# A change to a kernel

A Trainium2 kernel in raw Bass. Each change is traced through the code before it is run; then its result is given, and at the end why.

## The inputs

From the reference program:

~~~python
D_MODEL = 1024
BATCH = 1
SEQ = 256
DEPTH = 2
N_A_LAYERS = DEPTH // 2
N_B_LAYERS = DEPTH - N_A_LAYERS
RMS_EPS = 1e-6
GATED_NORM_EPS = 1e-5
SSM_EXPAND = 2
SSM_D_INNER = SSM_EXPAND * D_MODEL
SSM_HEAD_DIM = 64
SSM_N_HEADS = SSM_D_INNER // SSM_HEAD_DIM
SSM_N_GROUPS = 8
SSM_D_STATE = 128
SSM_CONV = 4
SSM_CHUNK = 128
SSM_CONV_DIM = SSM_D_INNER + 2 * SSM_N_GROUPS * SSM_D_STATE
SSM_IN_DIM = SSM_D_INNER + SSM_CONV_DIM + SSM_N_HEADS
ATT_PATTERNS = ((128, 1), (512, 4), (2048, 16))
ATT_N_GROUPS = len(ATT_PATTERNS)
ATT_HEAD_DIM = 128
ATT_HEADS_PER_GROUP = 8
ATT_KV_HEADS_PER_GROUP = 2
ATT_Q_DIM = ATT_N_GROUPS * ATT_HEADS_PER_GROUP * ATT_HEAD_DIM
ATT_KV_DIM = ATT_N_GROUPS * ATT_KV_HEADS_PER_GROUP * ATT_HEAD_DIM
ATT_OUT_DIM = ATT_HEADS_PER_GROUP * ATT_HEAD_DIM
ROPE_DIM = ATT_HEAD_DIM // 4
ROPE_THETA = 500000.0
FFN_DIM = 2816
FFN_CONV = 3
CHUNK = 64
RET_HEADS = 4
RET_QK_DIM = 256
RET_V_DIM = 512
RET_QK_W = RET_HEADS * RET_QK_DIM
def setup_inputs(seed=0):
    out = dict(first_inputs(seed))
    for name, value in second_inputs(seed + 1).items():
        if name != "x":
            out[name + "_2"] = value
    return out
def setup_inputs(seed=0):
    import zlib
    import numpy as np
    out = dict(_drawn_inputs(seed))
    spreads = {}
    factors = {'ssm_conv_b': 2.733,
     'ssm_d': 5.885,
     'ssm_norm': 3.941,
     'kv_norm': 8.0,
     'b_norm': 8.0,
     'ffn_norm': 3.376,
     'b_gate_2': 8.0,
     'ret_gn_g_2': 6.129,
     'conv_ln_g_2': 5.001,
     'conv_ln_b_2': 5.593,
     'b_conv_out_2': 3.33,
     'norm_xattn_g_2': 8.0,
     'norm_mem_g_2': 8.0,
     'norm_ffn_g_2': 2.776,
     'ffn_dw_b_2': 4.089,
     'norm_final_g_2': 2.842}
    for name, (base, spread) in spreads.items():
        noise = np.random.default_rng([zlib.crc32(name.encode()), seed]).standard_normal(out[name].shape)
        drawn = base * np.exp(spread * noise) if base else spread * noise
        out[name] = __import__('jax').numpy.asarray(drawn.astype(out[name].dtype))
    for name, factor in factors.items():
        out[name] = (out[name] * factor).astype(out[name].dtype)
    return out
~~~

## The kernel

This version passes the check below. Parts that the changes do not touch are left out, as marked.

~~~python
from contextlib import ExitStack, contextmanager
import numpy as np
import concourse.bass as bass
import concourse.mybir as mybir
F32 = mybir.dt.float32
F32R = mybir.dt.float32r
I32 = mybir.dt.int32
ACT = mybir.ActivationFunctionType
ALU = mybir.AluOpType
AX_X = mybir.AxisListType.X
P = 128
T = 256
TT = T // P
D = 1024
DC = D // P
# ... lines 16 to 18 left out
GROUPS_S = 8
SSM_TAPS = 4
FFN = 2816
FC = FFN // P
FFN_TAPS = 3
# ... lines 24 to 37 left out
HALF_TURN = float(np.nextafter(np.float32(np.pi), np.float32(0)))
WIDE = 2048
NARROW = (FC // 2) * P
RAW = 5
HI = 3
# ... lines 43 to 48 stand in the diff
    s += [("up_a", "feat", DC, FC, 0), ("down", "pair", FC // 2, 16, DC)]
    s += [("att_k", "feat", DC, 3, 0), ("att_v", "tok", DC, 3, DC), ("att_q", "feat", DC, 12, 2 * DC)]
    s += [("att_o", "feat", DC, 4, 0)]
    s += [("up_a", "feat", DC, FC, 0), ("down", "pair", FC // 2, 16, DC)]
    for _ in range(LAYERS2):
# ... lines 54 to 58 left out
        s += [("up_b", "feat", DC, FC, 0), ("down", "pair", FC // 2, 16, DC)]
    return s
class Seg:
    def __init__(self, name, kind, nk, units, chunk0, base, at):
        self.name, self.kind, self.nk, self.units, self.chunk0 = name, kind, nk, units, chunk0
        self.base, self.at = base, at
        self.size = NARROW if kind == "pair" else WIDE
def plan():
    segs, base, rows = [], 0, {WIDE: 0, NARROW: 0}
    for name, kind, nk, units, chunk0 in segments():
        s = Seg(name, kind, nk, units, chunk0, base, 0)
        s.at = rows[s.size]
# ... lines 71 to 75 left out
    for s in segs:
        s.peel = s.units
        n, first = 0, s.base + s.peel
# ... lines 79 to 94 left out
    at, where = 0, {}
# ... lines 96 to 99 left out
class Engine:
    def __init__(self, eng, order=None):
        self.eng, self.order = eng, order
        self.seen, self.turn, self.steps = {}, None, {}
    def value(self, sem, more=0):
        n = self.seen.get(sem, 0) + more
        return n if self.turn is None else self.turn * self.steps.get(sem, 0) + n
    def wait(self, sem, n=1):
        self.seen[sem] = self.seen.get(sem, 0) + n
        self.eng.wait_ge(sem, self.value(sem))
    def passed(self, sem, n):
        self.seen[sem] = self.seen.get(sem, 0) + n
    def mark(self, ins):
        self.seen[self.order] = self.seen.get(self.order, 0) + 1
        ins.then_inc(self.order, 1)
# ... lines 115 to 117 left out
    def loop(self, turns, steps):
        before = dict(self.seen)
# ... lines 120 to 122 left out
        self.turn, self.steps = None, {}
        for sem, n in self.seen.items():
            grown = n - before.get(sem, 0)
            assert grown == steps.get(sem, 0), (sem, grown, steps.get(sem))
            self.seen[sem] = before.get(sem, 0) + turns * grown
    def sweep(self, seg, body, steps=None):
        for u in range(seg.peel):
            body(u, u)
        first = seg.peel
# ... lines 132 to 138 left out
def build(nc, dram):
# ... lines 140 to 144 left out
    with ExitStack() as ctx:
# ... lines 146 to 149 left out
        def sem(name):
            return ctx.enter_context(nc.semaphore(name))
# ... lines 152 to 156 left out
        in_both = sb("in_both", [P, IN_CHUNKS, 2, T], F32R)
        in_hi, in_lo = in_both[:, :, 0], in_both[:, :, 1]
# ... lines 159 to 171 left out
        def view(at, *shape):
            n = int(np.prod(shape))
            assert at + n <= ARENA, (at, n, ARENA)
            v = arena[:, at:at + n]
            names = "abcd"[:len(shape)]
            if len(shape) > 1:
                v = v.rearrange(f"p ({' '.join(names)}) -> p {' '.join(names)}",
                                **{k: s for k, s in zip(names[1:], shape[1:])})
            return v
# ... lines 181 to 194 left out
        xw = view(10688, 4, HEAD_S)
        b_tok = view(10944, P)
        seg_m = [view(at, TT, 4, P) for at in (11072, 12096)]
        prev = view(13120, T)
        e_off = [view(at, T) for at in (13376, 13632, 9568)]
# ... lines 200 to 205 stand in the diff
        a_p = [view(9216, ATT_G * P), view(9600, ATT_G * T)]
        a_pt = view(10368, 2, 3 * ATT_G, P)
        rope_t = [view(at, 2, T)[0:2 * ROPE] for at in (9216, 9728, 10240, 12672)]
        a_s = [view(13184, ATT_G * P), view(13568, ATT_G * T)]
        qk = view(0, RH, 4, T)
        ret_y = view(0, 16, T)
        rv_tok = view(4096, TT, RH * RV)
        gate = view(4096, 16, T)
# ... lines 214 to 239 left out
        acc = [bank(f"acc{i}") for i in range(4)]
# ... lines 241 to 244 left out
        unit_done = sem("unit_done")
        acc_free = sem("acc_free")
# ... lines 247 to 249 left out
        v_order, a_order, p_order = sem("v_order"), sem("a_order"), sem("p_order")
# ... lines 251 to 257 left out
        early_v = sem("early_v")
# ... lines 259 to 261 left out
        inh_ready = sem("inh_ready")
        in_ready = sem("in_ready")
        hid_ready = sem("hid_ready")
        gin_ready = sem("gin_ready")
        conv_ready = sem("conv_ready")
        silu_ready = sem("silu_ready")
# ... lines 268 to 311 left out
        rs_v = sem("rs_v")
        ro_mm = sem("ro_mm")
        ro_a = sem("ro_a")
        v_mid = sem("v_mid")
        rstd_a = sem("rstd_a")
# ... lines 317 to 322 stand in the diff
        ln_v = sem("ln_v")
        ln_a = sem("ln_a")
        lnv_mm = sem("lnv_mm")
        lns_a = sem("lns_a")
        lnn_v = sem("lnn_v")
# ... lines 328 to 338 left out
        def walk():
            left = list(segs)
            def take(name):
                s = left.pop(0)
                assert s.name == name, (s.name, name)
                return s
            take.base = lambda: left[0].base
            take.next = lambda: left[0]
            return take
        n = NORM_PIECES
        pieces = [("norm", n), ("groups", GROUPS_S), ("norm", n), ("hid", FC)]
        pieces += [("norms", 2 * n), ("heads", ATT_H), ("norm", n), ("hid", FC)]
        pieces += LAYERS2 * [("norm", n), ("ret", 8), ("memory", n), ("conv", 2), ("mix", 4), ("xheads", XH),
                             ("norm", n), ("hid", FC)]
        piece, made, count = {}, {}, {"all": 0, "vector": 0, "pool": 0}
        for name, n in pieces:
            maker = "pool" if name in ("groups", "hid", "ret", "mix") else "vector"
            piece.setdefault(name, []).append(count["all"])
            made.setdefault(name, []).append(count[maker])
            count["all"] += n
# ... lines 359 to 364 stand in the diff
            return [acc[g % 4][:, m * T:(m + 1) * T] for m in range(2)]
        def scaled_units(nth):
            return EARLY * (nth + 1 - (nth > 4) - (nth > 7))
        def unit_bank(seg, j):
            return acc[(seg.base + j) % (2 if seg.name == "att_q" else 4)]
        def slots(first, n):
            at = first % IN_CHUNKS
            return slice(at, at + n)
        def wide_banks(g):
            first = g - g % 2
            return [acc[(first + m) % 4][:] for m in range(2)]
        def wcol(name, off=0):
            return cols[:, bass.ds(off + col[name], 1)]
# ... lines 378 to 381 left out
        def stages(*first_stack, second):
            for stage in first_stack:
                stage()
            for l in range(LAYERS2):
                for stage in second(l):
# ... lines 387 to 394 left out
        def _(sp):
# ... lines 396 to 426 left out
            def load(seg):
                src = dram["wide"] if seg.size == WIDE else dram["narrow"]
                def body(u, j):
# ... lines 430 to 434 left out
                    sp.wait_ge(unit_done, u + (seg.base - RAW + 1))
# ... lines 436 to 447 left out
            for s in segs:
# ... lines 449 to 454 left out
                if s.name == "gates":
                    sp.wait_ge(gin_ready, made["ret"][layer] + 8)
# ... lines 457 to 463 left out
        def _(pe):
            E = Engine(pe)
            take = walk()
            mm, transpose = nc.tensor.matmul, nc.tensor.transpose
            def parts(name, nth, n, each, low, per=1, first=0):
                high, made_low = piece[name][nth] + first, made[name][nth] + first
                return [(range(each * p, each * (p + 1)), high + per * (p + 1), low, made_low + per * (p + 1)) for p in range(n)]
            def units(name, second_half=None, after=None, needs=None, bank=None, within=None, early=None, early_at=0, stats=None, wide_tail=False):
                seg = take(name)
                wide = seg.kind == "tok_pair"
                nk, tiles = seg.nk, (2 if seg.kind in ("feat", "tok") or wide else 1)
                pair = seg.kind == "pair"
                halves = pair or wide
                def body(u, j):
# ... lines 478 to 481 left out
                    if pair and j % 2:
                        pe.wait_ge(gin_ready, second_half - 3)
                    if pair and j % 2 == 0:
                        pe.wait_ge(acc_free, u + (seg.base - 3))
                    if bank is not None:
                        pe.wait_ge(acc_free, u + seg.base)
# ... lines 488 to 493 stand in the diff
                    if seg.name == "att_q" and j >= 2:
                        pe.wait_ge(acc_free, g - 1)
                    own = acc[(seg.base + j // 2 % 2) % 4] if pair else unit_bank(seg, j) if bank is None else bank
                    outs = wide_banks(g) if wide else [own[:, m * T:(m + 1) * T] for m in range(tiles)]
                    def product(m, k, w, moving, start=False, stop=False):
                        first = early_at if early is not None and j < EARLY else seg.chunk0
                        if seg.name == "ssm_out" and k >= 14:
                            first -= 22
                        c = (first + k + (nk * (j % 2) if halves else 0)) % IN_CHUNKS
                        at = slice(m * P, (m + 1) * P)
# ... lines 504 to 510 stand in the diff
                                first = seg.chunk0 - (22 if seg.name == "ssm_out" and k >= 14 else 0)
                                c = first + k + (nk * (j % 2) if pair else 0)
                                ins = mm(own[:], hi[:, k, :], in_both[:, c].rearrange("p a l -> p (a l)"),
                                         start=k == 0 and begins, stop=k == nk - 1 and ends)
                            return ins
                        if begins and not ends:
                            both_parts(range(nk))
                        elif begins:
                            both_parts(range(1))
                        for k in range(nk):
                            if pair and j % 2 and k == nk - 3:
                                pe.wait_ge(gin_ready, second_half)
                            last = product(0, k, lo, in_hi)
                        if ends:
                            last = both_parts(range(1 if begins else 0, nk))
                    elif early == -1 and j == 0:
                        for m in range(tiles):
                            for k in range(nk):
                                if m == 0:
                                    if k == 0:
                                        pe.wait_ge(half_hi, 1)
                                    if k == nk // 2:
# ... lines 533 to 548 left out
                    elif early is not None and j < EARLY:
                        for m in range(tiles):
# ... lines 551 to 561 left out
                            if j == 1 and m == 0 and early == -1:
                                pe.wait_ge(sq_sum, 1)
                                mm(pA[:, 0:T], ones[:], sq[:, 0, :], start=True, stop=True).then_inc(ssum_ready, 1)
# ... lines 565 to 568 left out
                    elif needs and j == (0 if early is None else EARLY):
                        for m in range(tiles):
                            for chunks, high, _, _ in needs:
                                if m == 0:
                                    pe.wait_ge(inh_ready, high)
# ... lines 574 to 581 left out
                    else:
                        for m in range(tiles):
                            for k in range(nk):
                                if pair and j % 2 and k == nk - 3:
                                    pe.wait_ge(gin_ready, second_half)
# ... lines 587 to 591 left out
                    last.then_inc(unit_done, 1)
                    if after:
                        after(u, j)
                def groups(u, pieces):
# ... lines 596 to 600 left out
                    hi, lo = (w[:].rearrange("p (k n) -> p k n", k=nk) for w in weights(g))
                    for ready, signal in ((0, 1), (2, 3)):
                        for piece_of in pieces:
                            pe.wait_ge(inh_ready if ready == 0 else piece_of[2], piece_of[signal])
# ... lines 605 to 612 left out
                    if pieces[-1][0][-1] == nk - 1:
                        last.then_inc(unit_done, 1)
                return seg, body, groups
            def some_chunks(seg, u, ks, back, high, low, low_sem=in_ready):
# ... lines 617 to 621 left out
                hi, lo = (w[:].rearrange("p (k n) -> p k n", k=DC) for w in weights(g))
                pe.wait_ge(inh_ready, high)
# ... lines 624 to 631 left out
                if ks[-1] == DC - 1:
                    last.then_inc(unit_done, 1)
            def project(name, second_half=None, after=None, needs=None, **early):
                seg, body, _ = units(name, second_half, after, needs, **early)
                if seg.kind == "pair":
                    pe.wait_ge(acc_free, seg.base - 2)
                E.sweep(seg, body)
                return seg
            def norm_stats():
                E.wait(sum_ready, 1 + DC)
                mm(pA[:, 0:T], ones[:], ssum, start=True, stop=True).then_inc(ssum_ready, 1)
            def two_norm_stats():
                E.wait(sum_ready, 1 + DC)
                pe.wait_ge(twice_ready, 1)
                mm(pA[:, T:2 * T], ones[:], ssum2, start=True, stop=True)
                mm(pA[:, 0:T], ones[:], ssum, start=True, stop=True).then_inc(ssum_ready, 1)
            def ssd_first(g):
                pe.wait_ge(silu_ready, 2 * g + 2)
# ... lines 650 to 660 left out
            def ssd_second(g):
# ... lines 662 to 665 left out
                mm(pD[:, 0:T], b_tok, xw, start=True, stop=True).then_inc(st_mm, 1)
# ... lines 667 to 993 left out
        def _(dve):
            E = Engine(dve, v_order)
            take = walk()
            tt, ts, stt = nc.vector.tensor_tensor, nc.vector.tensor_scalar, nc.vector.scalar_tensor_tensor
            recip = nc.vector.reciprocal
            def split(u, seg, j):
                g = seg.base + j
                if isinstance(u, int) and g >= total:
                    return
                n = sizes[g]
                dve.wait_ge(hi_ready, u + (seg.base + 1))
                tt(w_lo[g % RAW][:, 0:n], raw[g % RAW][:, 0:n], w_hi[g % HI][:, 0:n], ALU.subtract).then_inc(lo_ready, 1)
            def scale_unit(seg, nth, u):
                dve.wait_ge(unit_done, seg.base + u + 1)
                bank = acc[(seg.base + u) % 4][:].rearrange("p (m l) -> p m l", m=2)
                tt(bank, bank, rstd[:].unsqueeze(1).broadcast_to([P, 2, T]), ALU.mult).then_inc(early_v, 1)
            def project(name, first=None, second=None, steps=None, last_first=False, between=False, nth=None, behind=0, at=6):
                seg = take(name)
                def body(u, j):
                    banks = banks_of(seg.base + j)
                    fixed = isinstance(u, int)
                    late = nth is not None and fixed and u < max(2, behind)
                    ahead = between or last_first and fixed and u == seg.units - 1
                    mine = not late and seg.base + j + 2 not in elsewhere
                    if mine and not ahead:
                        split(u + 2, seg, j + 2)
                    if nth is not None and fixed and u < EARLY:
                        if u >= 2 and not behind:
                            scale_unit(seg, nth, u)
                        dve.wait_ge(early_v, scaled_units(nth) + u + 1)
                    if first:
                        dve.wait_ge(unit_done, u + (seg.base + 1))
                        first(u, j, banks)
                    if late and behind:
                        if u == 1:
                            scale_unit(seg, nth, 2)
                        if u < 3:
                            split(u + 4, seg, j + 4)
                        elif u in (4, 5):
                            split(u + 3, seg, j + 3)
                        elif u == at:
                            split(9, seg, 9)
                    if mine and ahead:
                        split(u + 2, seg, j + 2)
                    if second:
                        second(u, j, banks)
                E.sweep(seg, body, steps)
                return seg
# ... lines 1042 to 1064 left out
            def residual(name, nth=None, gain=None, at=0, twice=False, beside=None, final=False):
# ... lines 1066 to 1107 left out
                def first(u, j, banks):
                    if kind == "pair":
                        if j % 2:
                            m = u // 2 if isinstance(u, int) else E.turn * 2 + j // 2
                            c = x[:, bass.ds(m, 1), :]
                            out = acc[(seg_base + j // 2 % 2) % 4]
                            added(c, out, side_by_side(name, j, last + 1)).then_inc(acc_free, 2)
                    elif kind == "deep":
                        c = x[:, bass.ds(u, 1), :]
                        added(c, acc[(seg_base + u) % 4], side_by_side(name, j, last + 1)).then_inc(acc_free, 1)
# ... lines 1118 to 1122 left out
                def second(u, j, banks):
                    if beside:
                        beside(u, j, banks)
                    if not (isinstance(u, int) and u == last):
                        sums_of(u, j)
# ... lines 1128 to 1142 left out
            def residual_pairs(name, nth, gain, at):
# ... lines 1144 to 1146 left out
                def add(u):
                    dve.wait_ge(unit_done, seg.base + u + 1)
                    bank = acc[(seg.base + u) % 4]
                    for m in range(2):
                        c = x[:, 2 * u + m, :]
                        ins = tt(c, bank[:, m * T:(m + 1) * T], c, ALU.add)
# ... lines 1153 to 1192 left out
            def scaled(name, src, r, out, signal, chunks=range(DC)):
                for c in chunks:
                    column = two_gain[:, c:c + 1] if name is None else wcol(name, c)
                    ins = stt(out=out[:, c, :], in0=src[:, c, :], scalar=column, in1=r[:], op0=ALU.mult, op1=ALU.mult)
# ... lines 1197 to 1216 left out
            def conv4(u):
# ... lines 1218 to 1220 left out
                for late in range(1, SSM_TAPS):
                    for m in range(2):
# ... lines 1223 to 1226 left out
                        ins = stt(out=o, in0=banks[m][:, 0:T - late], scalar=w, in1=o, op0=ALU.mult, op1=ALU.add)
# ... lines 1228 to 1283 left out
            def ssd_gate(g):
                dve.wait_ge(silu_ready, 17 + g)
                dve.wait_ge(y_ready, g + 1)
                y = xbc[:, 2 * g:2 * g + 2, :]
                tt(y, y, acc[g % 4][:].rearrange("p (c l) -> p c l", c=2), ALU.mult).then_inc(acc_free, 1)
# ... lines 1289 to 1295 left out
            def group_scaled(batch):
                y = xbc[:, 0:16]
                for i in range(4):
                    g = 4 * batch + i
                    dve.wait_ge(back_mm, g - g % 2 + 2)
                    for c in range(2):
                        ins = stt(out=y[:, 2 * g + c, :], in0=y[:, 2 * g + c, :], scalar=wcol("ssm_norm", 2 * g + c),
                                  in1=(pA, pB)[i // 2][:, i % 2 * T:(i % 2 + 1) * T], op0=ALU.mult, op1=ALU.mult)
                        E.mark(ins) if c == 0 else ins.then_inc(scaled_v, 1)
            def mamba():
# ... lines 1306 to 1314 left out
                for i in range(DC // 2):
                    dve.wait_ge(x_in[i], 16)
                    for c in (2 * i, 2 * i + 1):
                        ts(in_hi[:, DC + c, :], x[:, c, :], wcol("a_norm", c), None, ALU.mult).then_inc(early_hi, 1)
# ... lines 1319 to 1405 left out
                dve.wait_ge(inh_ready, piece["groups"][0] + GROUPS_S)
                tt(in_lo[:, 0:2, :], xbc[:, 14:16, :], in_hi[:, 0:2, :], ALU.subtract).then_inc(group_low, 1)
# ... lines 1408 to 1410 left out
            def taps3(out, bank, w, bias, last_to):
                def step(n):
                    if n == 0:
                        E.mark(ts(out, bank, w(2), None, ALU.mult) if bias is None else ts(out, bank, w(2), bias, ALU.mult, ALU.add))
                        return
                    o = out[:, n:T]
                    ins = stt(out=o, in0=bank[:, 0:T - n], scalar=w(2 - n), in1=o, op0=ALU.mult, op1=ALU.add)
                    E.mark(ins) if n == 1 else ins.then_inc(last_to, 1)
                return step
            def ffn_a(layer):
                def run():
                    nth = 2 * layer
# ... lines 1423 to 1425 left out
                    def first(u, j, banks):
                        r = j % 2
                        dve.wait_ge(gin_ready, u + (hid0 - 1))
                        a = taps3(f_g[:, r, :], banks[0], lambda t: wcol(conv, u * FFN_TAPS + t), None, conv_ready)
                        b = taps3(f_v[:, r, :], banks[1], lambda t: wcol(conv, u * FFN_TAPS + (FC * FFN_TAPS + t)), None, acc_free)
                        for n in range(FFN_TAPS):
                            if n:
                                E.settle(1)
                            a(n)
                            if n:
                                E.settle(2 - n)
                            b(n)
                    project(name, first, steps={v_order: 4}, nth=nth, behind=8)
                    E.passed(silu_ready, FC)
                    E.passed(inh_ready, FC)
# ... lines 1441 to 1443 left out
                    residual("down", nth + 1, "kv_norm", 0, twice=layer == 1, beside=angles if layer else memory_norm)
                    if layer:
                        stt(out=ssum2, in0=ssum, scalar=wcol("eps_rms"), in1=ssum2, op0=ALU.mult, op1=ALU.add
                            ).then_inc(twice_ready, 1)
                return run
            def ffn_b(l):
# ... lines 1450 to 1467 stand in the diff
                    else:
                        residual("down", final=True)
                return run
            def att_max(h, t):
                n = 2 * h + t
# ... lines 1473 to 1476 left out
                for i, b in enumerate(banks):
                    w = b.shape[-1]
                    ins = tt(a_s[t][:, at:at + w], b, att_masks[t][:, at:at + w], ALU.add)
                    at += w
                    E.mark(ins) if i < len(banks) - 1 else ins.then_inc(sc_read, 1)
# ... lines 1482 to 1487 left out
            def att_low(h):
                dve.wait_ge(inh_ready, piece["heads"][0] + h + 1)
                tt(in_lo[:, h, :], turn_z[:, 0:T], in_hi[:, h, :], ALU.subtract).then_inc(in_ready, 1)
# ... lines 1491 to 1498 left out
            def attention():
# ... lines 1500 to 1502 left out
                def queries(u, j, banks):
                    if j == 0:
                        dve.wait_ge(in_ready, made["norms"][0] + NORM_PIECES)
# ... lines 1506 to 1582 left out
            def glu(u, j, banks):
                E.wait(silu_ready)
                tt(c_pad[:, bass.ds(u, 1), CTAPS - 1:], banks[0].unsqueeze(1), glu_s[:, j % 2].unsqueeze(1), ALU.mult
                   ).then_inc(acc_free, 1)
            def conv_tap(l, tap, between=None):
                for c in range(DC):
# ... lines 1589 to 1595 left out
                    if isinstance(tap, int) and tap == 0:
                        ins = ts(cvo[:, c, :], src, w, wcol(f"dw_b{l}", c), ALU.mult, ALU.add)
                    else:
                        ins = stt(out=cvo[:, c, :], in0=src, scalar=w, in1=cvo[:, c, :], op0=ALU.mult, op1=ALU.add)
                    E.mark(ins) if c < DC - 1 else ins.then_inc(dw_v, 1)
# ... lines 1601 to 1610 left out
            def ret_gate(l, u):
# ... lines 1612 to 1614 left out
                for c in range(2):
                    ins = stt(out=ret_y[:, 2 * u + c, :], in0=pB[:, c * T:(c + 1) * T], scalar=wcol(f"ret_gain{l}", 2 * u + c),
                              in1=ret_s[:, u % 2, c, :], op0=ALU.mult, op1=ALU.mult)
                    E.mark(ins) if c == 0 else ins.then_inc(gated_v, 1)
            def ret_gated(l, u, banks):
                y, side = gate[:, u:u + 1, :], side_s[:, u % 2:u % 2 + 1, :]
# ... lines 1621 to 1623 left out
                tt(y, side, y, ALU.mult).then_inc(acc_free, 1)
            def mixer(l):
                def run():
# ... lines 1627 to 1632 left out
                    def between(u, j, banks):
                        glu(u, j, banks)
                        if l == 0 and j == 4:
                            E.wait(std_ready)
# ... lines 1637 to 1698 left out
                    def mixed(u, j, banks):
                        for m in range(2):
                            y = gate[:, bass.ds(u * 2 + (DC + m), 1), :]
                            ins = stt(out=y, in0=banks[m].unsqueeze(1), scalar=wcol(f"b_conv{l}", u * 2 + m), in1=y,
# ... lines 1703 to 1773 left out
        def _(act):
            E = Engine(act, a_order)
            take = walk()
            copy, fn = nc.scalar.copy, nc.scalar.activation
            def split(u, seg, j):
                g = seg.base + j
                if isinstance(u, int) and g >= total:
                    return
                n = sizes[g]
                turn = u // 4 if isinstance(u, int) else None
                act.wait_ge(raw_in[g % RAW], 16 * ((g // RAW) + 1) if turn is not None else E.turn * 16 + 16 * (g // RAW + 1))
                if g >= HI:
                    act.wait_ge(unit_done, u + (seg.base - HI + 1))
                copy(w_hi[g % HI][:, 0:n], raw[g % RAW][:, 0:n]).then_inc(hi_ready, 1)
            def project(name, use=None, steps=None, lag=0, nth=None, behind=0):
                seg = take(name)
                def used(u, j):
                    act.wait_ge(unit_done, u + (seg.base + 1))
                    if nth is not None and isinstance(u, int) and u < EARLY:
                        act.wait_ge(early_v, scaled_units(nth) + u + 1)
                    use(u, j, banks_of(seg.base + j))
                def body(u, j):
                    if nth is not None and isinstance(u, int) and u < max(2, behind):
                        if u >= 2:
                            split(u + 2, seg, j + 2)
                        if not behind:
                            used(u, j)
                            return
                        first = ((0, 0, 0, 1, 2, 4, 5, 7, 8), (0, 0, 0, 1, 2, 3, 4, 5, 7))[lag]
                        for late in range(first[u], first[u + 1]):
                            used(late, late)
                        return
                    if seg.base + j + 2 not in elsewhere:
                        split(u + 2, seg, j + 2)
                    if use and not (isinstance(u, int) and u < lag):
                        used(u - lag, j - lag)
                assert not lag or seg.peel
                E.sweep(seg, body, steps)
                for u in range(seg.units - lag, seg.units):
                    used(u, u)
                return seg
# ... lines 1815 to 1840 left out
            def residual(name, nth, gain, at):
                seg = take(name)
                def high(u):
                    act.wait_ge(acc_free, seg.base + u + 1)
                    for c in (2 * u, 2 * u + 1):
                        fn(in_hi[:, at + c, :], x[:, c, :], ACT.Copy, scale=wcol(gain, c)).then_inc(early_hi, 1)
# ... lines 1847 to 1884 left out
            def ssd_exp(g):
# ... lines 1886 to 1888 left out
                for t in range(TT):
                    for h in range(4):
                        row = seg_m[g % 2][:, t, h, :]
                        ins = fn(row, row, ACT.Exp, bias=cs[:, t, 4 * g + h:4 * g + h + 1])
                        E.mark(ins) if 4 * t + h < 7 else ins.then_inc(dec_a, 1)
            def ssd_state(g):
# ... lines 1895 to 1897 left out
                copy(prev, pD[:, 0:T]).then_inc(prev_a, 1)
# ... lines 1899 to 1901 left out
            def group_std(batch):
# ... lines 1903 to 1905 left out
                fn(small[:, 8 * batch:8 * batch + 8], pB[:, 8 * batch:8 * batch + 8], ACT.Sqrt, bias=wcol("eps_ln"),
                   scale=1.0 / (SSM_IN // GROUPS_S)).then_inc(group_a, 1)
            def group_high(g):
                act.wait_ge(scaled_v, g + 1)
                at = DC + 2 * g if g < 7 else 0
                copy(in_hi[:, at:at + 2, :], xbc[:, 2 * g:2 * g + 2, :]).then_inc(inh_ready, 1)
            def mamba():
                for i in range(DC // 2):
                    act.wait_ge(x_in[i], 16)
                    fn(sq[:, 2 * i:2 * i + 2, :], x[:, 2 * i:2 * i + 2, :], ACT.Square).then_inc(sq_ready, 1)
                    if i == 0:
                        act.wait_ge(first_in, 16)
                        copy(w_hi[0][:, 0:WIDE // 2], raw[0][:, 0:WIDE // 2]).then_inc(half_hi, 1)
                    if i == 1:
                        act.wait_ge(raw_in[0], 16)
                        copy(w_hi[0][:, WIDE // 2:], raw[0][:, WIDE // 2:]).then_inc(hi_ready, 1)
# ... lines 1922 to 1940 left out
                def dt_rows():
                    act.wait_ge(cs_mm, 1)
                    copy(cs_t, pD[0:64, 0:P]).then_inc(cst_a, 1)
                    act.wait_ge(dt_v, 4)
                    fn(dec_st, dec_st, ACT.Exp).then_inc(dt_a, 1)
                def tap(u):
                    act.wait_ge(unit_done, u + 1)
                    if u < EARLY:
                        act.wait_ge(early_v, u + 1)
# ... lines 1950 to 1952 left out
                    if u >= 3:
                        act.wait_ge(silu_ready, u - 2)
                    for m, chunk in enumerate(conv_chunks(u)):
                        ins = fn(cv[u % 3][:, m, :], acc[u % 4][:, m * T:(m + 1) * T], ACT.Identity, bias=wcol("ssm_conv_b", chunk),
                                 scale=wcol("ssm_conv_w", chunk * SSM_TAPS + SSM_TAPS - 1))
                        E.mark(ins) if m == 0 else ins.then_inc(tap_a, 1)
                def silu(u):
                    act.wait_ge(acc_free, u + 1)
                    c = conv_chunks(u)
                    out = xbc[:, c[0]:c[1] + 1, :] if u % 2 == 0 else xbc[:, c[0]:32:8, :]
                    fn(out, cv[u % 3], ACT.Silu).then_inc(silu_ready, 1)
# ... lines 1964 to 1996 left out
                def gate_silu(g):
                    act.wait_ge(unit_done, 17 + g)
                    fn(acc[g % 4][:], acc[g % 4][:], ACT.Silu).then_inc(silu_ready, 1)
# ... lines 2000 to 2036 left out
            def hidden(ready):
                def use(u, j, banks):
                    r = j % 2
                    E.wait(conv_ready)
                    fn(f_s[:, r, :], f_g[:, r, :], ACT.Silu).then_inc(silu_ready, 1)
                    ready(u)
                    copy(in_hi[:, bass.ds(u + DC, 1), :], f_h[:, r, :].unsqueeze(1)).then_inc(inh_ready, 1)
                return use
            def ffn_a(layer):
                def run():
                    norm()
                    project("up_a", hidden(lambda u: E.wait(hid_ready)), steps={conv_ready: 1, hid_ready: 1}, lag=1,
                            nth=2 * layer, behind=8)
# ... lines 2050 to 2052 left out
                        if layer == 1 and j == 5:
                            act.wait_ge(ang_v, 1)
                            E.mark(fn(sin2, ang[:, 2, :], ACT.Sin))
                            fn(cos2, ang[:, 3, :], ACT.Sin).then_inc(trig_a, 1)
                    project("down", beside)
                return run
# ... lines 2059 to 2067 stand in the diff
                act.wait_ge(mx_v, 2 * h + t + 1)
                if h:
                    act.wait_ge(pt_mm, 3 * h)
                fn(a_p[t], a_s[t], ACT.Exp, bias=small[:, t:t + 1], accum_out=small[:, 2 + t:3 + t]).then_inc(exp_a, 1)
            def att_norm(h, t):
                act.wait_ge(den_v, 2 * h + t + 1)
                fn(a_p[t], a_p[t], ACT.Copy, scale=small[:, 4 + t:5 + t]).then_inc(pn_v, 1)
            def att_turned(h, part):
# ... lines 2076 to 2078 left out
                src, first, n = ((turn_z[:, T:2 * T], 4, 2), (turn_x[:], 0, 4), (turn_y[:, 0:3 * P], 6, 3))[part]
                copy(a_pt[:, h % 2, first:first + n, :], src).then_inc(pt_a, 1)
            def att_high(h):
                act.wait_ge(o_mm, h + 1)
                copy(in_hi[:, h, :], turn_z[:, 0:T]).then_inc(inh_ready, 1)
            def rope_out(n, bank, scale):
                act.wait_ge(unit_done, rope_units[n] + 1)
                if n < 3:
                    act.wait_ge(early_v, EARLY * 2 + n + 1)
# ... lines 2088 to 2142 left out
            def glu_gate(base, u, j, banks):
                act.wait_ge(acc_free, u + (base - 1))
                fn(glu_s[:, j % 2, :], banks[1], ACT.Sigmoid).then_inc(silu_ready, 1)
# ... lines 2146 to 2167 left out
            def ret_std(l, h):
# ... lines 2169 to 2176 left out
                fn(small[:, 12:14], small[:, 10:12], ACT.Sqrt, bias=wcol("eps_ln"), scale=1.0 / RV).then_inc(rstd_a, 1)
            def ret_scaled(l, h):
                n = RH * l + h
                act.wait_ge(rrec_v, n + 1)
                for t, bk in enumerate((pC, pD)):
                    ins = fn(o_tok[h][:, :, t, :], bk[:].rearrange("p (a n) -> p a n", a=2), ACT.Copy, scale=small[:, 14 + t:15 + t])
                    E.mark(ins) if t == 0 else ins.then_inc(ro_a, 1)
            def ret_silu(l, seg, u):
                n = 8 * l + u
                act.wait_ge(unit_done, seg.base + u + 1)
                if n >= 2:
                    act.wait_ge(gated_v, n - 1)
                fn(ret_s[:, u % 2], acc[(seg.base + u) % 4][:].rearrange("p (m l) -> p m l", m=2), ACT.Silu).then_inc(acc_free, 1)
            def ret_high(l, u):
                act.wait_ge(gated_v, 8 * l + u + 1)
                copy(in_hi[:, 2 * u + RET_AT:2 * u + RET_AT + 2, :], ret_y[:, 2 * u:2 * u + 2, :]).then_inc(inh_ready, 1)
            def mixer(l):
                def run():
# ... lines 2195 to 2199 left out
                    E.wait(y_ready, 8)
# ... lines 2201 to 2221 left out
                    def conv_stats(u, j, banks):
                        if u >= 2:
                            act.wait_ge(acc_free, out_base + u - 1)
                        copy(side_s[:, u % 2, :], banks[1]).then_inc(side_a, 1)
# ... lines 2226 to 2235 left out
                    def conv_branch(u, j, banks):
# ... lines 2237 to 2240 left out
                        E.wait(lnn_v, NORM_PIECES // 2)
# ... lines 2242 to 2246 left out
                    def mixed(u, j, banks):
                        E.wait(val_ready)
                        copy(in_hi[:, bass.ds(u * 2 + MIX_AT, 2), :], gate[:, bass.ds(u * 2 + DC, 2), :]).then_inc(inh_ready, 1)
# ... lines 2250 to 2252 left out
            def x_exp(l, h):
# ... lines 2254 to 2257 left out
                for t in range(TT):
                    ins = fn(x_p[:, b, t, :], (pA, pB)[b][:, t * T:(t + 1) * T], ACT.Exp, bias=small[:, 2 * b + t:2 * b + t + 1],
                             accum_out=small[:, 4 + 2 * b + t:5 + 2 * b + t])
                    E.mark(ins) if t == 0 else ins.then_inc(xexp_a, 1)
            def x_turned(l, h):
                act.wait_ge(xpt_mm, XH * l + h + 1)
                copy(x_pt[:, h], pC[:].rearrange("p (s l) -> p s l", s=TT)).then_inc(xpt_a, 1)
            def x_high(l, h):
                act.wait_ge(xo_mm, XH * l + h + 1)
                at = HEADS_AT + 2 * h
                copy(in_hi[:, at:at + 2, :], (pD, pB)[h % 2][:].rearrange("p (c l) -> p c l", c=2)).then_inc(inh_ready, 1)
            def cross(l):
                def run():
# ... lines 2271 to 2283 left out
                    for u in range(4):
                        if u == 3:
                            act.wait_ge(unit_done, v.base + u + 1)
                            v_out(u, u, None)
                        split(u + 2, v, u + 2)
                        if u == 1:
                            act.wait_ge(unit_done, v.base + u + 1)
# ... lines 2291 to 2304 left out
            E.wait(ssum_ready)
            root(pB[:, 0:2], 1.0 / D, "eps_rms", std_ready, small[:, 0:2])
        @block.gpsimd
        def _(pool):
            E = Engine(pool, p_order)
            take = walk()
            tt, ts, stt = nc.gpsimd.tensor_tensor, nc.gpsimd.tensor_scalar, nc.gpsimd.scalar_tensor_tensor
            def skip(*names):
                for n in names:
                    take(n)
            def low_parts(name, first_piece, dst, src, before=None):
                seg = take(name)
                def body(u, j):
                    if before:
                        before(u, j)
                    pool.wait_ge(inh_ready, u + (first_piece + 1))
                    d = dst(u)
                    tt(in_lo[:, d, :], src(u, j), in_hi[:, d, :], ALU.subtract).then_inc(gin_ready, 1)
                E.sweep(seg, body)
            def ffn(name, n):
                def multiply(u, j):
                    seg_base, gates = seg.base, 16 + GROUPS_S + n * FC
                    pool.wait_ge(silu_ready, u + (gates + 1))
# ... lines 2328 to 2338 stand in the diff
            def mixer(l):
                def run():
                    skip("glu", "ret_q", "ret_k", "ret_v")
                    low_parts("ret_g", piece["ret"][l], lambda u: bass.ds(u * 2 + RET_AT, 2), lambda u, j: ret_y[:, bass.ds(u * 2, 2), :])
                    skip("gates", "ret_out", "mem_k")
                    low_parts("conv_out", piece["mix"][l], lambda u: bass.ds(u * 2 + MIX_AT, 2),
                              lambda u, j: gate[:, bass.ds(u * 2 + DC, 2), :])
# ... lines 2346 to 2351 left out
            def mamba():
                for g in range(GROUPS_S):
                    ssd_mask(g)
                for g in range(GROUPS_S - 1):
                    pool.wait_ge(inh_ready, piece["groups"][0] + g + 1)
                    d = slice(DC + 2 * g, DC + 2 * g + 2)
                    tt(in_lo[:, d, :], xbc[:, 2 * g:2 * g + 2, :], in_hi[:, d, :], ALU.subtract).then_inc(gin_ready, 1)
# ... lines 2359 to 2362 left out
def tiles(w, order=None):
# ... lines 2364 to 2367 left out
    nk, per = (8, 2) if k == D else ((16, 1) if k == 16 * P else (FC // 2, 1))
# ... lines 2369 to 2392 left out
    for first, sign in ((0, f(-1)), (ROPE, f(1))):
        t1[first:first + half, 0:T] = np.cos(ang)
        t1[first:first + half, T:2 * T] = sign * np.sin(ang)
    for t, at in ((0, 640), (1, 1024)):
# ... lines 2397 to 2412 left out
def arrays(v):
# ... lines 2414 to 2440 left out
    taps = lambda w: np.asarray(w).reshape(w.shape[0], -1, P).transpose(2, 1, 0).reshape(P, -1)
# ... lines 2442 to 2477 left out
~~~

## The check

Each version is built for the chip and then run in the instruction-level simulator with its race detector on. The run must end, and the outputs must be finite and agree with the reference within bounds. A version can fail by a data race, a semaphore race, a deadlock, NaN or inf, wrong values, a read of memory that it has not written, or a refusal by the build. The simulator fills memory that was never written with NaN and refuses most reads of bytes that still belong to an earlier tile.

## Change 1, to the kernel above

~~~diff
--- before.py
+++ after.py
@@ -43,6 +43,7 @@
 IN_CHUNKS = DC + FC
 CONV_AT, MIX_AT, MEM_AT, XN_AT, HEADS_AT, RET_AT, MIXER_AT, LATE_AT = 0, DC, 22, 0, DC, 6, 22, 22
 EARLY = 3
+TWO_FROM, TWO_TO = 8, 19
 WARM = 20, 8, 2, 5
 def segments():
     s = [("xbc", "feat", DC, 16, 0), ("z", "feat", DC, 8, 0), ("ssm_out", "deep", SSM_C, 8, DC)]
@@ -200,6 +201,7 @@
         cs_t = view(9824, P)[0:TT * HEADS_S]
         mem0 = view(4096, DC, T)
         f_g, f_v, f_s, f_h = (view(512 * n, 2, T) for n in range(4))
+        f_b = view(4096, 2, 2, T)
         kq_t = view(0, ATT_G * (ATT_KV + ATT_H), T)
         k_t, q_t = kq_t[:, 0:ATT_G * ATT_KV], kq_t[:, ATT_G * ATT_KV:]
         v_tok = view(7680, TT, ATT_G * ATT_KV * HD)
@@ -317,6 +319,7 @@
         rrec_v = sem("rrec_v")
         rt_mm = sem("rt_mm")
         side_a = sem("side_a")
+        side_b = sem("side_b")
         gated_v = sem("gated_v")
         ln_sum = sem("ln_sum")
         ln_mm = sem("ln_mm")
@@ -359,6 +362,10 @@
             count[maker] += n - (name == "groups")
         def side_by_side(name, j, units):
             return name == "down" and j < units - 2 or name == "ssm_out" and 2 <= j < units - 1 or name == "ret_out"
+        casts_ahead = {0: 4, 1: 5, 2: 6, 4: 7, 5: 8, 7: 9}
+        def two_banks(seg, u):
+            pair = (seg.base + TWO_FROM - 1) % 4 // 2 ^ 1 ^ (u - TWO_FROM) % 2
+            return acc[2 * pair], acc[2 * pair + 1]
         def weights(g):
             return w_hi[g % HI], w_lo[g % RAW]
         def banks_of(g):
@@ -488,6 +495,8 @@
                     elif wide:
                         if j % 2 == 0:
                             pe.wait_ge(acc_free, u + (seg.base - 2))
+                    elif seg.name == "up_b" and j >= TWO_FROM:
+                        pe.wait_ge(acc_free, g - 1)
                     elif not pair and g >= 4:
                         pe.wait_ge(acc_free, u + (seg.base - 3))
                     hi, lo = (w[:, 0:nk * (4 if wide else tiles) * P].rearrange("p (k n) -> p k n", k=nk) for w in weights(g))
@@ -504,7 +513,21 @@
                         if seg.kind in ("tok", "tok_pair"):
                             return mm(outs[m], moving[:, c, at], w[:, k, :], start=start, stop=stop)
                         return mm(outs[m], w[:, k, at], moving[:, c, :], start=start, stop=stop)
-                    if side_by_side(seg.name, j, seg.units):
+                    if seg.name == "up_b" and TWO_FROM <= j < TWO_TO:
+                        banks = two_banks(seg, j)
+                        def both_inputs(m, ks):
+                            for k in ks:
+                                ins = mm(banks[m][:], hi[:, k, m * P:(m + 1) * P], in_both[:, seg.chunk0 + k].rearrange("p a l -> p (a l)"),
+                                         start=k == 0, stop=k == nk - 1)
+                            return ins
+                        for m in range(2):
+                            both_inputs(m, range(1))
+                        for m in range(2):
+                            for k in range(nk):
+                                mm(banks[m][:, 0:T], lo[:, k, m * P:(m + 1) * P], in_hi[:, seg.chunk0 + k, :], start=False, stop=False)
+                        for m in range(2):
+                            last = both_inputs(m, range(1, nk))
+                    elif side_by_side(seg.name, j, seg.units):
                         begins, ends = not (pair and j % 2), not pair or j % 2 == 1
                         def both_parts(ks):
                             for k in ks:
@@ -1450,18 +1473,49 @@
                 def run():
                     norm(f"f_norm{l}", 5 + 3 * l)
                     hid0 = made["hid"][2 + l]
-                    def first(u, j, banks):
-                        g = taps3(f_g[:, j % 2, :], banks[1], lambda t: wcol(f"f_conv{l}", u * FFN_TAPS + t),
+                    nth = 5 + 3 * l
+                    seg = take("up_b")
+                    def taps(u, gate):
+                        g = taps3(f_g[:, u % 2, :], gate, lambda t: wcol(f"f_conv{l}", u * FFN_TAPS + t),
                                   wcol(f"f_bias{l}", u), conv_ready)
                         for n in range(FFN_TAPS):
                             g(n)
                             if n < FFN_TAPS - 1:
                                 E.settle()
-                    def second(u, j, banks):
+                    def first(u):
+                        if u < EARLY:
+                            dve.wait_ge(early_v, scaled_units(nth) + u + 1)
+                        dve.wait_ge(unit_done, seg.base + u + 1)
+                        taps(u, banks_of(seg.base + u)[1])
+                    def second(u):
                         E.wait(silu_ready)
                         dve.wait_ge(gin_ready, u + (hid0 - 1))
-                        tt(f_h[:, j % 2, :], f_s[:, j % 2, :], banks[0], ALU.mult).then_inc(acc_free, 1)
-                    project("up_b", first, second, steps={v_order: 2, silu_ready: 1}, between=True, nth=5 + 3 * l, behind=8, at=7)
+                        tt(f_h[:, u % 2, :], f_s[:, u % 2, :], banks_of(seg.base + u)[0], ALU.mult).then_inc(acc_free, 1)
+                    def halves_added(u):
+                        banks, f = two_banks(seg, u), f_b[:, u % 2]
+                        for m in range(2):
+                            dve.wait_ge(side_b, 2 * ((TWO_TO - TWO_FROM) * l + u - TWO_FROM) + m + 1)
+                            ins = tt(f[:, m, :], f[:, m, :], banks[m][:, 0:T], ALU.add)
+                            E.mark(ins) if m == 0 else ins.then_inc(acc_free, 1)
+                    for u in range(TWO_FROM):
+                        first(u)
+                        if u == 1:
+                            scale_unit(seg, nth, 2)
+                        if u in casts_ahead:
+                            split(casts_ahead[u], seg, casts_ahead[u])
+                        second(u)
+                    split(TWO_FROM + 2, seg, TWO_FROM + 2)
+                    for u in range(TWO_FROM, TWO_TO):
+                        halves_added(u)
+                        dve.wait_ge(acc_free, seg.base + u + 1)
+                        taps(u, f_b[:, u % 2, 1])
+                        E.passed(silu_ready, 1)
+                        split(u + 3, seg, u + 3)
+                    for u in range(TWO_TO, seg.units):
+                        first(u)
+                        if u < seg.units - 1:
+                            split(u + 3, seg, u + 3)
+                        second(u)
                     E.passed(inh_ready, FC)
                     if l + 1 < LAYERS2:
                         residual("down", 6 + 3 * l, f"mix_norm{l + 1}", 0)
@@ -2059,9 +2113,42 @@
             def ffn_b(l):
                 def run():
                     norm()
-                    base = take.base()
-                    project("up_b", hidden(lambda u: act.wait_ge(acc_free, u + (base + 1))), steps={conv_ready: 1},
-                            nth=5 + 3 * l, behind=8)
+                    seg = take("up_b")
+                    def silu(u):
+                        E.wait(conv_ready)
+                        fn(f_s[:, u % 2, :], f_g[:, u % 2, :], ACT.Silu).then_inc(silu_ready, 1)
+                    def high(u):
+                        copy(in_hi[:, u + DC, :], f_h[:, u % 2, :]).then_inc(inh_ready, 1)
+                    def used(u):
+                        silu(u)
+                        act.wait_ge(acc_free, seg.base + u + 1)
+                        high(u)
+                    def side(u):
+                        act.wait_ge(unit_done, seg.base + u + 1)
+                        for m in range(2):
+                            copy(f_b[:, u % 2, m, :], two_banks(seg, u)[m][:, T:2 * T]).then_inc(side_b, 1)
+                    done = (0, 1, 2, 4, 5, 7)
+                    for n in range(6):
+                        split(n + 4, seg, n + 4)
+                        for u in range(done[n], done[n + 1] if n < 5 else done[n]):
+                            used(u)
+                    silu(TWO_FROM - 1)
+                    split(TWO_FROM + 2, seg, TWO_FROM + 2)
+                    for u in range(TWO_FROM, TWO_TO):
+                        side(u)
+                        split(u + 3, seg, u + 3)
+                        if u > TWO_FROM:
+                            E.wait(hid_ready)
+                        else:
+                            act.wait_ge(acc_free, seg.base + u)
+                        high(u - 1)
+                        silu(u)
+                    E.wait(hid_ready)
+                    high(TWO_TO - 1)
+                    for u in range(TWO_TO, seg.units):
+                        if u < seg.units - 1:
+                            split(u + 3, seg, u + 3)
+                        used(u)
                     project("down")
                 return run
             def att_exp(h, t):
@@ -2328,11 +2415,18 @@
                     pool.wait_ge(acc_free, u + (seg_base + 1))
                     pool.wait_ge(gin_ready, u + (made["hid"][n] - 1))
                     tt(f_h[:, j % 2, :], f_s[:, j % 2, :], f_v[:, j % 2, :], ALU.mult).then_inc(hid_ready, 1)
+                def multiply_sum(u, j):
+                    if not TWO_FROM <= u < TWO_TO:
+                        return
+                    pool.wait_ge(silu_ready, 16 + GROUPS_S + n * FC + 8 * (n - 1) + u + 1)
+                    pool.wait_ge(acc_free, u + (seg.base + 1))
+                    pool.wait_ge(gin_ready, u + (made["hid"][n] - 1))
+                    tt(f_h[:, j % 2, :], f_s[:, j % 2, :], f_b[:, j % 2, 0, :], ALU.mult).then_inc(hid_ready, 1)
                 def run():
                     nonlocal seg
                     seg = take.next()
                     low_parts(name, piece["hid"][n], lambda u: bass.ds(u + DC, 1), lambda u, j: f_h[:, j % 2].unsqueeze(1),
-                              multiply if name == "up_a" else None)
+                              multiply if name == "up_a" else multiply_sum)
                     skip("down")
                 seg = None
                 return run
~~~

### Trace

1. Hunks in order.
 - Constants `TWO_FROM, TWO_TO = 8, 19`.
 - View `f_b = view(4096, 2, 2, T)`, arena columns 4096 to 5119.
 - Semaphore `side_b`.
 - Helpers `casts_ahead` and `two_banks` (PSUM `acc`).
 - PE wait for `up_b` with j >= 8.
 - PE product for units 8..18 over two banks.
 - DVE `ffn_b` written out: `halves_added`, `taps`, splits.
 - ACT `ffn_b` written out: `side`, `silu`, `high`.
 - Pool `multiply_sum` for units 8..18, raising `hid_ready`.

2. Banks. Let b7 = (base+7)%4. `(seg.base + TWO_FROM - 1) % 4 // 2 ^ 1 ^ (u - TWO_FROM) % 2` binds `^` last, so unit 8 takes the pair without b7, unit 9 the pair with b7, and they alternate. Unit 17 is on b7's pair and unit 18 on the other.
 PE waits `acc_free >= g - 1` = base+j-1, so units up to j-2 are free. Unit 8 needs units up to 6 free: only unit 7 may be live, in the other pair. Unit 9 needs 7 free, and it is. Unit 19 falls on (b7+12)%4 = b7 with 17 free; unit 20 on b7+1 with 18 free; unit 21 on b7+2 with 19 free.
 Does `down` start on a live bank? Its first bank is (base+22)%4 = b7+3, and its wait of base+20 leaves only 20 and 21 live, on b7+1 and b7+2. Its second bank is b7, and unit 19 is free by then. No overlap.

3. Accumulation. `both_inputs(m, range(1))` starts 512 columns in bank m, exactly one 2 KiB bank. The lo product adds to columns 0:T with start False, then k = 1..7 adds to all 512. The two open groups sit in different banks, so the Trainium skill's PSUM page gives no bit-clearing between them.
 Column halves are hi·in_hi + lo·in_hi and hi·in_lo; their sum is the former three-term product. `seg.chunk0` is 0, nk 8, weight slices m*P of a 256-wide row. The last matmul raises `unit_done`, after all others in PE order.

4. Evacuation. ACT `side(u)` waits `unit_done >= base+u+1`, copies `[:, T:2T]` of both banks to `f_b[:, u % 2, m]`, raising `side_b` each time. DVE waits 2*(11*l+u-8)+m+1: 1 and 2 at unit 8, 21 and 22 at unit 18, 23 first for l=1. Increments match.
 Bank collision? DVE reads bank m only after ACT's copy m completed; ACT may then be on the other bank. PE is on the other pair. During `side(8)` DVE may still read unit 7's bank, which is in the other pair.
 The add takes one PSUM input and one SBUF input, legal. `acc_free` rises on m=1, after both copies and, in DVE's FIFO, after the m=0 add.

5. DVE read-after-write: `dve.wait_ge(acc_free, seg.base + u + 1)` stands before `taps(u, f_b[:, u % 2, 1])`. Closed. Pool's read of half 0 waits for the same value. Gate is index 1 and value index 0, as in the removed `banks[1]` and `banks[0]`.

6. Reuse of `f_b`. `side(10)` overwrites slot 0 last read by Pool's multiply 8 and DVE's taps 8. ACT iteration 9 waits `hid_ready` for unit 8, and `silu(8)` waited `conv_ready`. At 18, iteration 17 waited for 16. Both readers are covered.

7. Reuse of `f_g`, since the DVE wait on silu became `E.passed(silu_ready, 1)`. Taps(10) overwrites what silu(8) reads: `side_b` for 10 comes after ACT saw `hid_ready(8)`, and Pool raised that after waiting for silu(8). Taps 8 and 9 follow `second(6)` and `second(7)`, which waited. Taps(19) overwrites what silu(17) reads: DVE has seen `side_b` of 18, issued on ACT after silu(17), and the Trainium skill's PSUM page states ScalarE's queue is strict FIFO. The kernel's own pattern of marking only the last of several ACT instructions leans on the same order. Taps(20) follows the wait through silu(19).

8. Reuse of `f_s` and `f_h`. silu(8) follows `acc_free` of 6 in `used(6)`; silu(9) follows `acc_free >= base+8`; silu(10) follows hid_ready(9); silu(19) follows hid_ready(18). Pool's `f_h` write at u waits `gin_ready >= hid0+u-1`, meaning low(u-2), which itself waited for high(u-2). DVE's `second(19)` has the same wait for low(17), finished after Pool's write 17.

9. Pool count. silu before `up_b`: 16+8, two `up_a` of 22, and 8 `glu` units per layer (`c_pad` has DC chunks). With n=2: 24+44+8 = 76; the formula gives 76+u+1. With n=3: 24+66+16 = 106, also right. The call giving n is left out, but `piece["hid"][n]` served `up_b` already. `seg` is set in `run` before the body reads it. `hid_ready`: 11 increments, ACT waits 10 in the loop (9..18) plus one after. Equal.

10. Splits. ACT: n=0..5 casts 4..9, then 10, then 11..21, then 22 and 23; formerly 4..23. `used` runs 0; 1; 2,3; 4; 5,6, then silu(7), with high(7) in iteration 8. DVE: `casts_ahead` gives 4..9, then 10, 11..21, 22, 23. Same set. Whether `elsewhere` names any of 22, 23 is left out. Overwrite of `w_hi[(u+3)%3]` waits for unit u done, enough for slot and for `w_lo`.

11. Deadlock? Unit 8: PE needs lo 8 (DVE at 5) and acc_free of 6. ACT side(8), split(11), then acc_free of 7, which DVE's `second(7)` gives after silu(7). DVE split(10) needs ACT's cast 10, issued after silu(7). DVE taps(8) then split(11), already queued before ACT's blocking wait. ACT silu(8) needs taps(8). Pool low(7) needs high(7), issued before silu(8); multiply(8) follows. Iteration 9: PE unit 9 needs acc_free of 7 and lo 9; present. Iteration 18: the same with cast 21. Unit 19: split(22) on ACT follows high(18), needing Pool 18, whose silu, sum and low(16) are done; DVE waits for that cast after taps(19). No cycle. PE unit 20 needs 18 free, unit 21 needs 19 free.

12. Bookkeeping. silu_ready on DVE: 8+11+3 = 22. conv_ready on ACT: 7+1+11+3 = 22. Extra v_order marks enter `E.seen`. scale_unit of unit 2 still follows first(1). ACT's dropped early_v waits guarded no read of ACT's own.

13. Is arena 4096..5119 live during `up_b`? `gate` and `rv_tok` also cover it within a mixer, so the early memory image cannot persist there; the views of the cross attention are left out. Nothing printed holds data there across ffn_b. Semaphore total cannot be formed, one is added.

14. Weighing: nothing printed fails. The riskiest access is ACT's overwrite of `f_b[:, u % 2]`, closed by `E.wait(hid_ready)` one iteration earlier, with the arena overlap as the residue that cannot be read. The forecast is a pass.

Verdict before the run: it passes the check (chance of passing: 82 in 100).

### Result

The version passed the check.

## Why change 1 passed

A near version deadlocked:

~~~text
DeadlockException: Deadlock detected!
simulate(): machine quiescent with 53 timeline(s) still parked — deadlock:
  core 0 I-11442: parked on SemWait { wait: SyncWait { sync_type: semaphore, id: 108, ant_name: Some("acc_free"), wait_mode: sem_ge_imm, wait_value: Some(214), wait_reg: None }, receive_overhead_ns: 29 }
  core 0 I-114
~~~

From that version to this one:

~~~diff
--- before.py
+++ after.py
@@ -2142,5 +2142,5 @@
                         else:
                             act.wait_ge(acc_free, seg.base + u)
-                            high(u - 1)
+                        high(u - 1)
                         silu(u)
                     E.wait(hid_ready)
~~~

The fragile place is the Pool chain for units 8 to 18. Its `low_parts` body runs `multiply_sum`, then `pool.wait_ge(inh_ready, u + (first_piece + 1))`, so each unit's `high` must be issued before Pool can multiply the next unit. The line `high(u - 1)`, outside the branch, gives every trip its `inh_ready` increment.

In the near version that call stood only under `else`, so it ran at u = 8 alone. Trip 9 waits for `hid_ready` of unit 8, then skips `high(8)`. Pool, past multiply 8, waits for `inh_ready` of unit 8. ACT trip 10 issues `side(10)` and cast 13, then waits for `hid_ready` of unit 9, which Pool never reaches. DVE finishes `taps` of unit 10 and `split` 13, then waits for `side_b` of unit 11. PE computes units 11 and 12, and unit 13 needs `acc_free` of unit 11.

The message shows `acc_free` with `wait_value: Some(214)` unmet. That instruction is likely PE's unit 13 or something behind the same stall, since no engine is named. The rule comes from the code: an increment that another queue waits for must be issued before its own queue waits for work behind that wait.

The trace in hindsight. The forecast was right. Step 11 decided it: it set `high(7)` before `silu(8)` and followed Pool through multiply 8. It then closed trip 9 with only PE's inputs and never followed `high(8)`. Step 12 totals `silu_ready` and `conv_ready` but not `inh_ready`, the count that the near version breaks; here `high` runs for 0 to 6, 7, 8 to 17, 18 and 19 to 21, which is 22.



Steps 9, 10 and 13 rest partly on left-out lines: the value of `n` and the glu count, `elsewhere`, and the cross-attention views. The result settles these doubts for the simulator, with step 7's reliance on ACT order. Chip behaviour was not run.

To carry over. When a loop over engines is written out by hand with a special first trip, count each semaphore increment over all trips, and check that the call feeding another queue's next wait lies outside the first-trip branch.
